# A change to a kernel

A Trainium2 kernel in raw Bass. Each change is traced through the code before it is run; then its result is given, and at the end why.

## The inputs

From the reference program:

~~~python
D_MODEL = 1024
BATCH = 1
SEQ = 256
DEPTH = 2
N_A_LAYERS = DEPTH // 2
N_B_LAYERS = DEPTH - N_A_LAYERS
RET_HEADS = 4
RET_QK_DIM = D_MODEL // RET_HEADS
RET_V_DIM = 2 * RET_QK_DIM
RET_CHUNK = 128
RET_THETA = 10000.0
RET_IN_WIDTH = 2 * RET_HEADS * RET_QK_DIM + 2 * RET_HEADS * RET_V_DIM
DIFF_HEADS = 8
DIFF_HEAD_DIM = D_MODEL // (2 * DIFF_HEADS)
DIFF_V_DIM = 2 * DIFF_HEAD_DIM
ROPE_THETA = 500000.0
ROPE_DIM = DIFF_HEAD_DIM // 4
Q_BLOCK = 128
PEER_HEADS = 8
PEER_N_KEYS = 128
PEER_N_EXPERTS = PEER_N_KEYS * PEER_N_KEYS
PEER_KEY_DIM = 256
PEER_TOPK = 16
PEER_CHUNK = 128
DN_ALPHA = (2 * DEPTH) ** 0.25
DN_BETA = (8 * DEPTH) ** -0.25
LN_EPS = 1e-5
DEPTH_2 = 1
CHUNK = 64
D_A = D_MODEL // 2
N_A = 64
H_A = D_A // N_A
LORA_W = max(32, int(round(1.8 * D_A ** 0.5 / 32)) * 32)
LORA_A = max(32, int(round(1.8 * D_A ** 0.5 / 32)) * 32)
LORA_G = max(32, int(round(0.6 * D_A ** 0.8 / 32)) * 32)
LNX_EPS = 64e-5
D_B = D_MODEL // 2
HD_B = 64
def setup_inputs(seed=0):
    out = dict(first_inputs(seed))
    for name, value in second_inputs(seed + 1).items():
        if name != "x":
            out[name + "_2"] = value
    return out
def setup_inputs(seed=0):
    import zlib
    import numpy as np
    out = dict(_drawn_inputs(seed))
    spreads = {}
    factors = {'diff_subln_g': 6.605,
     'rwkv_w_up_2': 8.0,
     'rwkv_a0_2': 5.395,
     'rwkv_k_k_2': 4.751,
     'rwkv_k_a_2': 3.59,
     'rwkv_lnx_g_2': 4.011,
     'rwkv_lnx_b_2': 8.0,
     'fox_q_norm_2': 7.01,
     'fox_k_norm_2': 7.829,
     'ffn2_norm_2': 3.04}
    for name, (base, spread) in spreads.items():
        noise = np.random.default_rng([zlib.crc32(name.encode()), seed]).standard_normal(out[name].shape)
        drawn = base * np.exp(spread * noise) if base else spread * noise
        out[name] = __import__('jax').numpy.asarray(drawn.astype(out[name].dtype))
    for name, factor in factors.items():
        out[name] = (out[name] * factor).astype(out[name].dtype)
    return out
~~~

## The kernel

This version passes the check below. Parts that the changes do not touch are left out, as marked.

~~~python
import math
from contextlib import ExitStack
import numpy as np
import concourse.bass as bass
from concourse import mybir
F32 = mybir.dt.float32
U32 = mybir.dt.uint32
FR = mybir.dt.float32r
ALU = mybir.AluOpType
ACT = mybir.ActivationFunctionType
AX = mybir.AxisListType.X
T = 256
DM = 1024
UNIT = 1024
NR = 4
NH = 3
# ... lines 17 to 43 left out
def weight_tiles():
    out = []
    def add(name, idx, by="V"):
        out.append((name, idx, by))
    def peer(l):
# ... lines 49 to 91 left out
TILE = {(name, idx): i for i, (name, idx, _) in enumerate(TILES)}
SPLIT = [i for i, (_, _, by) in enumerate(TILES) if by]
NTH = {i: m for m, i in enumerate(SPLIT)}
class Signal:
    def __init__(self, sem):
        self.sem, self.n, self.value = sem, 0, {}
    def done(self, ins, *name):
        ins.then_inc(self.sem, 1)
        self.n += 1
        if name:
            self.value[name] = self.n
    def also(self, *name):
        self.value[name] = self.n
# ... lines 105 to 110 left out
def b3(ap, shape, at):
    return ap.unsqueeze(at).broadcast_to(shape)
def as32(ap):
    return ap.bitcast(F32)
def program(nc, A, out):
    ctx = ExitStack()
    with ctx:
# ... lines 118 to 127 left out
        W, WF = both("W", 32768)
        ring = [sb(f"ring{i}", UNIT) for i in range(NR)]
        hi = [sbr(f"hi{i}", UNIT) for i in range(NH)]
        lo = [sbr(f"lo{i}", UNIT) for i in range(NH)]
# ... lines 132 to 138 left out
        nsel = sb("nsel", 256)[:, :]
        oht, ohr = both("oht", 2048)
        xT = xTr[:, :].rearrange("p (c t) -> p c t", c=8)
# ... lines 142 to 161 left out
            def parts(self, chunks, at=None):
                if at is not None:
                    self.top = at
                o = self.top
                self(chunks * 512)
                return WF[:, o:o + chunks * 512].rearrange("p (c t) -> p c t", c=chunks)
        mm = Signal(sem("s_matmul"))
# ... lines 169 to 178 left out
        def at(signal, *name):
            return signal.sem, 0 if counting[0] else signal.value[name]
        def low(i):
            return at(lo_p if TILES[i][2] == "P" else lo_v, i)
# ... lines 183 to 186 left out
        bank_of, held, before, emptied = {}, [None] * 8, {}, {}
        def ps(*name):
            return psum[bank_of[name]]
        def empties(signal, *name):
            emptied[name] = (signal.sem, signal.n)
        a_ = Area()
        tabs = a_(RT)
        R_CS, R_SC = tabs[:, 0:512], tabs[:, 512:1024]
        R_masks = tabs[:, 1024:].rearrange("p (h n) -> p h n", h=4)
        R_qk = [a_(512) for _ in range(2)]
        R_m1, R_m2, R_sT = a_(512), a_(512), a_(384)
        R_v, R_sg, R_yn = [[a_(512) for _ in range(2)] for _ in range(3)]
        R_st, R_mv, R_rr = a_(12), a_(4), a_(2)
        R_xq = [a_(512) for _ in range(2)]
        R_ygT = a_.parts(16)
        Wv = W[:, :].rearrange("p (a t) -> p a t", t=256)
        a_ = Area(PEER_A0 * 256)
        P_qT = a_(4096).rearrange("p (c t) -> p c t", c=16)
        P_sc = [a_(2048) for _ in range(2)]
        P_scw, P_cand, P_cw, P_s16, P_i16f = a_(2048), a_(2048), a_(256), a_(256), a_(256)
        P_topv, P_ev = a_(128), a_(128)
        P_jf = [a_(128) for _ in range(2)]
        P_ssum, P_rinv = a_(8), a_(8)
        P_picks = [[a_(128) for _ in range(3)] for _ in range(2)]
        P_i16u, P_posu, P_ju = a_(256).bitcast(U32), a_(128).bitcast(U32), a_(128).bitcast(U32)
        P_ut = [oht[:, 512:768], oht[:, 768:1024]]
        sv3 = selT[:, :].rearrange("p (z t) -> p z t", z=3)
# ... lines 214 to 224 left out
        for tt in range(2):
# ... lines 226 to 234 left out
        F_t1, F_t2, F_t3 = ([oht[:, o:o + 256], oht[:, o + 256:o + 512]] for o in (512, 1024, 1536))
# ... lines 236 to 241 left out
        M_U = [a_(514).rearrange("p (c t) -> p c t", c=2) for _ in range(2)]
        M_lgd, M_Lc, M_eP, M_eN, M_av, M_kk, M_kn, M_tmp = (a_(1024) for _ in range(8))
# ... lines 244 to 295 left out
        def j2(z):
            return z.rearrange("p (j t) -> p j t", j=2)
        def tok3(z, tt, c):
            return z[:, tt, c * 128:c * 128 + 128]
        def weave(parts):
            parts = list(parts)
            while parts:
# ... lines 303 to 319 stand in the diff
                k = turn.get(among, 0)
                turn[among] = k + 1
                b = among[k % len(among)]
                bank_of[name], before[name] = b, held[b]
                held[b] = name
                if before[name] is not None and not counting[0]:
                    pe.wait_ge(*emptied[before[name]])
                return psum[b]
            def parts(stage, src, nchunk, among=tuple(range(8))):
                for c in range(0, nchunk, 2):
                    b = bank(stage, "T", c, among=among)
                    for j in range(2):
# ... lines 332 to 348 stand in the diff
                    n = NTH[i] % NH
                    pe.wait_ge(*low(i))
                    if first:
                        pe.wait_ge(*at(dve, stage, "Tl", 2 * q))
                    for k in range(2):
                        for tt in range(2):
                            kk = q * 2 + k
                            xh = xT[:, kk, tt * 128:tt * 128 + 128]
                            xl = xT[:, kk, 256 + tt * 128:256 + tt * 128 + 128]
                            h, l = hi[n][:, k * 512:k * 512 + 512], lo[n][:, k * 512:k * 512 + 512]
# ... lines 359 to 365 left out
            def mat_out(name, tiles, lhs, ready, among=tuple(range(8))):
                bs = [bank(name, k, among=among) for k in range(4)]
                for k, i in enumerate(tiles):
                    v = lhs(k)
                    n = NTH[i] % NH
                    pe.wait_ge(*low(i))
                    for w in ready(k):
                        pe.wait_ge(*w)
                    for tt in range(2):
                        ah, al = v[:, tt * 128:tt * 128 + 128], v[:, 256 + tt * 128:256 + tt * 128 + 128]
                        for nh in range(2):
                            b = bs[tt * 2 + nh]
                            h, l = hi[n][:, nh * 512:nh * 512 + 512], lo[n][:, nh * 512:nh * 512 + 512]
                            pe.matmul(b, ah, h, start=k == 0, stop=False)
                            pe.matmul(b, ah, l, start=False, stop=False)
                            ins = pe.matmul(b, al, h, start=False, stop=k == len(tiles) - 1)
                    mm.done(ins, "eaten", i)
                mm.also(name, "out")
            def retention():
                pe.wait_ge(*loaded("first"))
                parts("x0", lambda tt, c: tok3(x, tt, c), 8)
# ... lines 387 to 397 stand in the diff
                    pe.wait_ge(*at(dve, "ret_rope", h, 1))
                    for c in range(2):
# ... lines 400 to 404 left out
                    for _ in mat_n([TILE["ret_vg", h * 8 + 4 + j] for j in range(4)], "x0", "ret_g", h):
# ... lines 406 to 412 left out
                pe.wait_ge(*at(dve, "ret_yn", 3))
                parts(("ret", 3), lambda tt, c: R_yn[tt][:, c * 128:c * 128 + 128], 4)
                mat_out("ret_out", [TILE["ret_out", i] for i in range(16)], lambda k: R_ygT[:, k, :],
                        lambda k: [at(dve, ("ret", 3), "Tl", 2)] if k == 0 else [])
# ... lines 417 to 426 stand in the diff
                    for g in range(4):
                        b = bank("peer_s", l, tt, g)
                        for j in range(4):
                            hp = g * 4 + j
                            o = (hp % 8) * 128
                            ins = pe.matmul(b[:, j * 128:j * 128 + 128], P_qT[:, hp, tt * 128:tt * 128 + 128],
                                            ring[kt[hp // 8] % NR][:, o:o + 128], start=True, stop=True)
# ... lines 434 to 448 stand in the diff
                    pe.wait_ge(*at(act, "hot", l, g))
                    pe.wait_ge(*at(dve, "hot", l, g))
# ... lines 451 to 456 left out
            def diff():
                pe.wait_ge(*at(dve, "norm", 0, 1))
                parts("diff", lambda tt, c: tok3(x, tt, c), 8)
                for z in range(3):
                    for nb in range(2):
                        for _ in mat_n([TILE[D_names[z], nb * 4 + j] for j in range(4)], "diff", "diff_p", z, nb,
                                       first=z + nb == 0):
# ... lines 464 to 470 left out
                def heads(tt, h0):
# ... lines 472 to 476 left out
                    for h in range(h0, h0 + 4):
# ... lines 478 to 492 left out
                        if h == h0:
                            ob = bank("diff_o", tt, h0, among=(4 + tt * 2 + h0 // 4,))
# ... lines 495 to 502 left out
                mat_out("diff_out", [TILE["diff_out", i] for i in range(8)], lambda k: D_oT[:, k, :],
                        lambda k: [at(dve, "diff_oT", "Tl", k)] if k % 2 == 0 else [])
# ... lines 505 to 512 stand in the diff
                pe.wait_ge(*at(dve, "rms", "mix"))
                parts("mix", lambda tt, c: tok3(M_xs, tt, c), 8)
                res = set()
                RW, FX, LATE = (0, 1, 2, 3), (4, 5, 6), (4, 5, 6, 7)
                def prod(name, lhs, rhs, g):
                    b = bank(*name, among=RW)
                    for j in range(4):
                        ins = pe.matmul(b[:, j * 128:j * 128 + 128], lhs(g * 4 + j), rhs(g * 4 + j), start=True, stop=True)
# ... lines 521 to 528 stand in the diff
                    pe.wait_ge(*at(act, "lora_in"))
                    pe.wait_ge(*loaded("lora"))
                    for c in range(0, 4, 2):
                        for name, wt, rows, chunk in (("w_up", M_upt, slice(0, 32), 12), ("a_up", M_upt, slice(32, 64), 12),
                                                      ("g_up", M_gpt, slice(0, 96), 13)):
                            b = bank(name, c, among=RW)
# ... lines 535 to 724 left out
                mat_out("w_out", [TILE["w_out", i] for i in range(8)], lambda k: M_mT[:, k, :],
                        lambda k: [at(dve, "mixT", "Tl", k)] if k % 2 == 0 else [])
            retention()
            peer(0)
            diff()
            peer(1)
# ... lines 731 to 740 stand in the diff
            def split(i):
                while todo[0] < len(SPLIT) and SPLIT[todo[0]] <= i:
                    m, j = todo[0], SPLIT[todo[0]]
                    a.wait_ge(*arrived(j))
                    if m >= NH:
# ... lines 746 to 760 stand in the diff
                    a.wait_ge(*at(mm, stage, "T", c))
                    if gain is None:
                        act.done(a.activation(dst[:, c:c + 2, 0:256], pv, ACT.Copy), stage, "Th", c)
                    else:
                        for j in range(2):
                            act.done(a.activation(dst[:, c + j, 0:256], pv[:, j, :], ACT.Identity, scale=pc(gain, c + j)),
                                     stage, "Th", c)
            def natural(stage, nchunk, dst):
                for c in range(2, nchunk, 4):
                    a.wait_ge(*at(mm, stage, "T", c))
                    act.done(a.activation(dst[:, c:c + 2, :], j2(ps(stage, "T", c)), ACT.Copy), stage, "Tn", c)
                    empties(act, stage, "T", c)
            def rms(stage, xs, after):
                a.wait_ge(*at(dve, *after))
                for tt in range(2):
                    act.done(a.activation(xs[:, tt, :], x[:, tt, :], ACT.Square, accum_out=rs_s[:, tt:tt + 1]), "squares", stage)
            def retention():
                parts("x0", 8, xT)
                for h in range(4):
# ... lines 780 to 788 stand in the diff
                        a.wait_ge(*at(mm, "ret_v", h))
                        act.done(a.activation(R_v[tt], ps("ret_v", h, tt), ACT.Copy), "ret_v", h, tt)
# ... lines 791 to 793 left out
                    for tt in range(2):
                        a.wait_ge(*at(mm, "ret_g", h))
                        if h:
                            a.wait_ge(*at(dve, "ret_yn", h - 1))
                        act.done(a.activation(R_sg[tt], ps("ret_g", h, tt), ACT.Silu), "ret_g", h, tt)
                        empties(act, "ret_g", h, tt)
                parts(("ret", 3), 4, R_ygT[:, 12:16, :])
                for i in range(16):
                    split(TILE["ret_out", i] + 2)
            def peer(l):
# ... lines 804 to 835 stand in the diff
                    for s in range(na):
                        act.done(a.activation(hot[:, s, 0, :], iota, ACT.Abs, bias=nsel[:, g * 4 + s:g * 4 + s + 1]))
                    for s in range(na):
                        a.wait_ge(act.sem, first + s + 1)
                        act.done(a.activation(hot[:, s, 0, :], hot[:, s, 0, :], ACT.Relu, bias=1.0, scale=-1.0), "hot", l, g)
                def prep(k):
                    a.wait_ge(*at(dve, "gated", l, 63))
                    if k >= 4:
                        a.wait_ge(*at(mm, "eaten", TILE["peer_v", l * 128 + k - 4]))
                    act.done(a.activation(P_prep[:, k % 4, 0:256], Wv[:, k, :], ACT.Copy), "prep", l, k)
# ... lines 846 to 855 left out
            def diff():
# ... lines 857 to 870 left out
                def heads(tt, h0):
# ... lines 872 to 884 left out
                    act.done(a.activation(D_o[:, tt, h0 * 128:h0 * 128 + 512], ps("diff_o", tt, h0), ACT.Copy), "diff_o", tt, h0)
# ... lines 886 to 890 left out
            def ffn(n, after):
                rms(("ffn", n), F_xs, after)
                parts(("ffn", n), 8, xT, f"ffn{n}")
                def cut(i):
                    a.wait_ge(*at(dve, "gated_h", n, i))
# ... lines 896 to 908 stand in the diff
            def mixer():
                rms("mix", M_xs, ("ffn", 1))
                parts("mix", 8, xT, "mix")
                res = set()
                def rwkv():
# ... lines 914 to 920 stand in the diff
                    act.done(a.activation(M_P[0:32, 12, :], M_P[0:32, 12, :], ACT.Tanh))
                    act.done(a.activation(M_P[0:96, 13, :], M_P[0:96, 13, :], ACT.Sigmoid), "lora_in")
                    yield
                    for c in range(0, 4, 2):
# ... lines 925 to 931 left out
                        act.done(a.activation(c4(M_gT)[:, c:c + 2, :], j2(ps("g_up", c)), ACT.Copy), "g_up", c)
# ... lines 933 to 1062 left out
            a.wait_ge(*at(dve, "ffn", 2))
            for tt in range(2):
                act.done(a.activation(S_xs[:, tt, :], x[:, tt, :], ACT.Square, accum_out=rs_s[:, tt:tt + 1]), "squares", "last")
        def vector_program(v):
            todo = [0]
            def step(fn, *args, name=()):
                if dve.n:
                    v.wait_ge(dve.sem, dve.n)
                dve.done(fn(*args), *name)
            def tt_(out, a, b, op, name=()):
                step(v.tensor_tensor, out, a, b, op, name=name)
            def ts_(out, a, s1, s2, op0, op1=None, name=()):
                if s2 is None:
                    step(v.tensor_scalar, out, a, s1, None, op0, name=name)
                else:
                    step(v.tensor_scalar, out, a, s1, s2, op0, op1, name=name)
            def stt_(out, a, s, b, op0, op1, name=()):
                step(v.scalar_tensor_tensor, out, a, s, b, op0, op1, name=name)
            def red_(out, a, op, name=()):
                step(v.tensor_reduce, out, a, AX, op, name=name)
            def split(i):
                while todo[0] < len(SPLIT) and SPLIT[todo[0]] <= i:
                    m, j = todo[0], SPLIT[todo[0]]
                    if TILES[j][2] == "V":
# ... lines 1087 to 1096 stand in the diff
                    v.wait_ge(*at(act, stage, "Th", c))
                    if gain is None:
                        tt_(dst[:, c:c + 2, 256:512], pv, as32(dst[:, c:c + 2, 0:256]), ALU.subtract, name=(stage, "Tl", c))
                    else:
                        for j in range(2):
                            stt_(dst[:, c + j, 256:512], pv[:, j, :], pc(gain, c + j), as32(dst[:, c + j, 0:256]),
                                 ALU.mult, ALU.subtract, name=(stage, "Tl", c))
                    empties(dve, stage, "T", c)
            def natural(stage, nchunk, dst):
                for c in range(0, nchunk, 4):
                    v.wait_ge(*at(mm, stage, "T", c))
                    step(v.tensor_copy, dst[:, c:c + 2, :], j2(ps(stage, "T", c)), name=(stage, "Tn", c))
# ... lines 1109 to 1127 left out
            def rms(stage, xs):
                v.wait_ge(*at(act, "squares", stage))
                rsqrt(rs_r, rs_s, 1.0 / DM, RMS_EPS, "rms", stage)
                for tt in range(2):
                    ts_(xs[:, tt, :], x[:, tt, :], rs_r[:, tt:tt + 1], None, ALU.mult, name=("rms", stage))
            def retention():
                parts("x0", 8, xT)
                for h in range(4):
# ... lines 1136 to 1147 stand in the diff
                        split(TILE["ret_vg", h * 8 + j] + 2)
                    v.wait_ge(*at(mm, "ret_s", h))
# ... lines 1150 to 1157 left out
                    rsqrt(R_rr, R_mv.rearrange("p (a s) -> p a s", a=2)[:, :, 1], 1.0, LN_EPS, "ret", h)
                    for tt in range(2):
                        ts_(R_yn[tt], ps("ret_y", h, tt), R_mv[:, tt * 2:tt * 2 + 1], R_rr[:, tt:tt + 1], ALU.subtract, ALU.mult)
                        empties(dve, "ret_y", h, tt)
                        v.wait_ge(*at(act, "ret_g", h, tt))
                        tt_(R_yn[tt], R_yn[tt], R_sg[tt], ALU.mult, name=("ret_yn", h))
                parts(("ret", 3), 4, R_ygT[:, 12:16, :])
                for i in range(16):
# ... lines 1166 to 1171 stand in the diff
                    for c in range(16):
                        o = c * 16
                        if c % 4 == 0:
                            v.wait_ge(*at(act, "peer_s", l, tt, c // 4))
# ... lines 1176 to 1255 stand in the diff
                                                 b3(sv3[:, 0, g * 4 + na:g * 4 + 4], [128, n, 128], 2), ALU.is_equal))
                        for s in range(np_, 4):
                            tk = g * 4 + s
                            dve.done(v.tensor_scalar(hot[:, s, 1, :], iota, sv3[:, 1, tk:tk + 1], sv3[:, 2, tk:tk + 1],
                                                     ALU.is_equal, ALU.mult), "hot", l, g)
                    if g >= 2:
                        q = g - 2
                        wg = Wv[:, :, q * 4:q * 4 + 4]
# ... lines 1264 to 1281 left out
            def diff():
# ... lines 1283 to 1339 left out
                for tt in range(2):
                    ov = D_o[:, tt, :].rearrange("p (h d) -> p h d", h=8)
                    tt_(ov, ov, b3(D_rr[:, tt, :], [128, 8, 128], 2), ALU.mult)
                    stt_(ov, ov, 1.0 - LAM_INIT, b3(D_sub, [128, 8, 128], 1), ALU.mult, ALU.mult, name=("diff_norm",))
# ... lines 1344 to 1347 left out
            def ffn(n):
                rms(("ffn", n), F_xs)
                parts(("ffn", n), 8, xT, f"ffn{n}")
                def cut(i):
                    v.wait_ge(*at(act, "hidden", n, i))
                    tt_(F_hid[:, i, 256:512], F_t2[i % 2], as32(F_hid[:, i, 0:256]), ALU.subtract, name=("hidden", n, i))
# ... lines 1354 to 1366 stand in the diff
                v.wait_ge(*at(mm, ("ffn_out", n), "out"))
                for k in range(4):
                    xv = x[:, k // 2, k % 2 * 512:k % 2 * 512 + 512]
                    stt_(xv, ps(("ffn_out", n), k), 0.5, xv, ALU.mult, ALU.add, name=("ffn", n))
                    empties(dve, ("ffn_out", n), k)
            def mixer():
# ... lines 1373 to 1379 stand in the diff
                r_, k_, v_ = M_P[:, 0:4, :], M_P[:, 4:8, :], M_P[:, 8:12, :]
                def mm4(m):
                    return b3(m, [128, 4, 128], 1)
                def mm8(m):
                    return b3(M_mkp[:, m * 64:m * 64 + 64], [128, 8, 64], 1)
                def flat(z):
                    return z.rearrange("p c t -> p (c t)")
                def rwkv():
                    for i in range(7):
# ... lines 1389 to 1395 stand in the diff
                                 name=("shift", i))
                        yield
                    res.add("shift")
# ... lines 1399 to 1401 left out
                    ts_(M_lgd, M_lgd, -math.exp(-0.5), None, ALU.mult)
# ... lines 1403 to 1611 left out
        def gpsimd_program(p):
# ... lines 1613 to 1630 left out
            def power(v, *name):
# ... lines 1632 to 1634 left out
                pool.done(p.tensor_tensor(v, v, mh.broadcast_to(shape) if len(shape) == 2 else b3(mh, shape, 1), ALU.pow),
                          "rsqrt", *name)
            def peer(l):
                for i in range(128):
                    split(TILE["peer_u", l * 128 + i] + 2)
                for g in range(64):
# ... lines 1641 to 1648 stand in the diff
                        tk = g * 4 + s
                        pool.done(p.tensor_scalar(hot[:, s, 1, :], iota, sv3[:, 1, tk:tk + 1], sv3[:, 2, tk:tk + 1],
# ... lines 1651 to 1654 left out
            def mixer_rwkv():
                for _ in range(7):
                    yield
                res.add("shift")
                for _ in range(5):
# ... lines 1660 to 1717 left out
            p.wait_ge(*at(dve, "mix", "Tl", 6))
# ... lines 1719 to 1724 left out
        def sync_program(sp):
            for i, (name, idx, _) in enumerate(TILES):
                if i >= NR:
                    j = i - NR
                    sp.wait_ge(*(low(j) if TILES[j][2] else at(mm, "eaten", j)))
# ... lines 1730 to 1800 left out
def layout(v):
# ... lines 1802 to 1839 left out
    lo = np.zeros((1024, 256), f)
    lo[:, 0:64] = win[:, 1536:1600]
    lo[:, 128:224] = win[:, 1600:1696]
    shift = np.concatenate([tiles_t(win[:, :1536]), tiles_t(lo)])
# ... lines 1844 to 1852 left out
        "ret_qk": np.concatenate(qk), "ret_vg": np.concatenate(vg), "ret_out": tiles_o(v["ret_w_out"][0]),
        "peer_q": np.concatenate([tiles_t(v["peer_w_q"][l]) for l in range(2)]),
        "peer_k": v["peer_subkeys"].reshape(2, 2, 8, 128, 128).transpose(0, 1, 4, 2, 3).reshape(4, 128, UNIT),
        "peer_u": np.concatenate([tiles_t(v["peer_u"][l].T)
                                  for l in range(2)]),
# ... lines 1858 to 1862 left out
        "in_shift": shift, "in_fox": tiles_n(fox[:, :1536]),
# ... lines 1864 to 1880 left out
~~~

## The check

Each version is built for the chip and then run in the instruction-level simulator with its race detector on. The run must end, and the outputs must be finite and agree with the reference within bounds. A version can fail by a data race, a semaphore race, a deadlock, NaN or inf, wrong values, a read of memory that it has not written, or a refusal by the build. The simulator fills memory that was never written with NaN and refuses most reads of bytes that still belong to an earlier tile. The race detector takes semaphore waits and drains, with what follows from them, as order. Queue order serves between TensorE's matmuls and transposes, except in the row-tile case below; on another engine it does not order a compute instruction's write after an earlier compute instruction's read, whatever the distance. It also counts as data races, when nothing orders them, two engines on one PSUM bank and 32-partition quadrant, reads included; two matmuls from different row tiles of one tiling mode into one bank and quadrant; and two Pool instructions in which different Q7 cores both read or both write the same 16 partitions, the cores being counted from each operand's start partition. A wait on an engine's compute instruction covers its earlier compute instructions. Most reads of SBUF or PSUM bytes last written under another tensor's name are refused, padding included.

## Change 1, to the kernel above

~~~diff
--- before.py
+++ after.py
@@ -303,17 +303,7 @@
                 for q in list(parts):
                     if next(q, "end") == "end":
                         parts.remove(q)
-        TOPK_STEPS = 68
-        def topk_tile(step):
-            steps = 0
-            for i in range(128):
-                steps += 1 + i % 2
-                if steps >= step:
-                    return i
-        def exp_tile(tt):
-            return topk_tile(TOPK_STEPS * tt + 54)
-        def pick_tile(tt):
-            return topk_tile(TOPK_STEPS * (tt + 1) + 1)
+        EXP_TILE, PICK_TILE = (22, 48), (30, 58)
         def tensor_program(pe):
             turn = {}
             def bank(*name, among=tuple(range(8))):
@@ -332,17 +322,21 @@
                         for tt in range(2):
                             ins = pe.transpose(b[:, j * 256 + tt * 128:j * 256 + tt * 128 + 128], src(tt, c + j), ident)
                     mm.done(ins, stage, "T", c)
-            def mat_t(i, stage, *name, among=tuple(range(8)), first=False):
+            def mat_t(tiles, stage, *name, among=tuple(range(8)), first=False):
                 b = bank(*name, among=among)
-                n = NTH[i] % NH
-                pe.wait_ge(*low(i))
-                for k in range(8):
-                    if first and k % 2 == 0:
-                        pe.wait_ge(*at(dve, stage, "Tl", k))
-                    pe.matmul(b, hi[n][:, k * 128:k * 128 + 128], xT[:, k, :], start=k == 0, stop=False)
-                    ins = pe.matmul(b[:, 0:256], lo[n][:, k * 128:k * 128 + 128], xT[:, k, 0:256], start=False, stop=k == 7)
-                mm.done(ins, *name)
-                mm.also("eaten", i)
+                for j, i in enumerate(tiles):
+                    n = NTH[i] % NH
+                    o = b[:, j * 256:j * 256 + 256]
+                    pe.wait_ge(*low(i))
+                    for k in range(8):
+                        if first and j == 0 and k % 2 == 0:
+                            pe.wait_ge(*at(dve, stage, "Tl", k))
+                        h, l = hi[n][:, k * 128:k * 128 + 128], lo[n][:, k * 128:k * 128 + 128]
+                        pe.matmul(o, h, xT[:, k, 0:256], start=k == 0, stop=False)
+                        pe.matmul(o, h, xT[:, k, 256:512], start=False, stop=False)
+                        ins = pe.matmul(o, l, xT[:, k, 0:256], start=False, stop=k == 7)
+                    mm.done(ins, "eaten", i)
+                mm.also(*name)
             def mat_n(tiles, stage, *name, among=tuple(range(8)), first=False):
                 bs = [bank(*name, tt, among=among) for tt in range(2)]
                 for q, i in enumerate(tiles):
@@ -387,11 +381,10 @@
                 q, k = R_qk
                 for h in range(4):
                     for z in range(2):
-                        for j in range(2):
-                            mat_t(TILE["ret_qk", (h * 2 + z) * 2 + j], "x0", "ret_qk", h, z, j, first=(h, z, j) == (0, 0, 0))
-                            if z and j == 0 and h:
-                                pe.wait_ge(*at(dve, "ret_yn", h - 1))
-                                parts(("ret", h - 1), lambda tt, c: R_yn[tt][:, c * 128:c * 128 + 128], 4)
+                        mat_t([TILE["ret_qk", (h * 2 + z) * 2 + j] for j in range(2)], "x0", "ret_qk", h, z, first=h + z == 0)
+                        if z and h:
+                            pe.wait_ge(*at(dve, "ret_yn", h - 1))
+                            parts(("ret", h - 1), lambda tt, c: R_yn[tt][:, c * 128:c * 128 + 128], 4)
                     for _ in mat_n([TILE["ret_vg", h * 8 + j] for j in range(4)], "x0", "ret_v", h):
                         pass
                     b = bank("ret_s", h)
@@ -417,10 +410,10 @@
             def peer(l):
                 pe.wait_ge(*at(dve, "norm", l, 0))
                 parts(("peer", l), lambda tt, c: tok3(x, tt, c), 8)
-                for i in range(16):
-                    mat_t(TILE["peer_q", l * 16 + i], ("peer", l), "peer_q", l, i, first=i == 0)
+                for i in range(0, 16, 2):
+                    mat_t([TILE["peer_q", l * 16 + i + j] for j in range(2)], ("peer", l), "peer_q", l, i, first=i == 0)
                 kt = [TILE["peer_k", l * 2 + j] for j in range(2)]
-                pe.wait_ge(*at(dve, "sum", "peer_q", l, 15))
+                pe.wait_ge(*at(dve, "peer_q", l, 14))
                 for i in kt:
                     pe.wait_ge(*arrived(i))
                 for tt in range(2):
@@ -434,15 +427,15 @@
                         mm.done(ins, "peer_s", l, tt, g)
                 for i in kt:
                     mm.also("eaten", i)
-                for i in range(128):
+                for i in range(0, 128, 2):
                     for tt in range(2):
-                        if i == pick_tile(tt):
+                        if i == PICK_TILE[tt]:
                             b = bank("peer_pick", l, tt)
                             pe.wait_ge(*at(dve, "picks", l, tt))
                             for z in range(3):
                                 ins = pe.transpose(b[:, z * 128:z * 128 + 128], P_picks[tt][z], ident)
                             mm.done(ins, "peer_pick", l, tt)
-                    mat_t(TILE["peer_u", l * 128 + i], None, "peer_u", l, i)
+                    mat_t([TILE["peer_u", l * 128 + i + j] for j in range(2)], None, "peer_u", l, i)
                 for g in range(64):
                     p = g % 4
                     b = bank("peer_g", l, g)
@@ -505,8 +498,8 @@
             def ffn(n):
                 pe.wait_ge(*at(dve, "rms", ("ffn", n)))
                 parts(("ffn", n), lambda tt, c: tok3(F_xs, tt, c), 8)
-                for i in range(44):
-                    mat_t(TILE[f"f{n}_13", i], ("ffn", n), "ffn", n, i, first=i == 0)
+                for i in range(22):
+                    mat_t([TILE[f"f{n}_13", 2 * i + j] for j in range(2)], ("ffn", n), "ffn", n, i, first=i == 0)
                 mat_out(("ffn_out", n), [TILE[f"f{n}_2", i] for i in range(22)], lambda k: F_hid[:, k, :],
                         lambda k: [at(dve, "hidden", n, 21)] if k == 0 else [])
             def mixer():
@@ -521,8 +514,7 @@
                     mm.done(ins, *name)
                 def rwkv():
                     for i in range(7):
-                        for j in range(2):
-                            mat_t(TILE["in_shift", 2 * i + j], "mix", "shift", i, j, among=RW, first=i + j == 0)
+                        mat_t([TILE["in_shift", 2 * i + j] for j in range(2)], "mix", "shift", i, among=RW, first=i == 0)
                         yield
                     res.add("shift")
                     yield
@@ -731,10 +723,8 @@
             ffn(1)
             mixer()
             ffn(2)
-        half_at = {}
         def scalar_program(a):
             todo = [0]
-            halves = []
             def step(*args, name=(), **kw):
                 a.wait_ge(act.sem, act.n)
                 act.done(a.activation(*args, **kw), *name)
@@ -746,15 +736,6 @@
                         a.wait_ge(*at(mm, "eaten", SPLIT[m - NH]))
                     hid.done(a.activation(hi[m % NH][:, :], ring[j % NR][:, :], ACT.Copy), j)
                     todo[0] += 1
-            def half(*name, places=(0, 256), base=None):
-                u = len(halves) % 2
-                base = oht if base is None else base
-                half_at[name] = base[:, places[u]:places[u] + 256]
-                a.wait_ge(*at(mm, *name))
-                if len(halves) >= 2:
-                    a.wait_ge(*at(dve, "sum", *halves[-2]))
-                act.done(a.activation(half_at[name], ps(*name)[:, 256:512], ACT.Copy), "half", *name)
-                halves.append(name)
             def parts(stage, nchunk, dst, gain=None):
                 for c in range(0, nchunk, 2):
                     pv = j2(ps(stage, "T", c))
@@ -780,9 +761,8 @@
                     for z in range(2):
                         for j in range(2):
                             split(TILE["ret_qk", (h * 2 + z) * 2 + j] + 2)
-                            half("ret_qk", h, z, j)
-                            if z and j == 0 and h:
-                                parts(("ret", h - 1), 4, R_ygT[:, h * 4 - 4:h * 4, :])
+                        if z and h:
+                            parts(("ret", h - 1), 4, R_ygT[:, h * 4 - 4:h * 4, :])
                     for j in range(4):
                         split(TILE["ret_vg", h * 8 + j] + 2)
                     for tt in range(2):
@@ -804,32 +784,33 @@
                 parts(("peer", l), 8, xT)
                 for i in range(16):
                     split(TILE["peer_q", l * 16 + i] + 2)
-                    half("peer_q", l, i)
                 for tt in range(2):
                     for g in range(4):
                         a.wait_ge(*at(mm, "peer_s", l, tt, g))
                         act.done(a.activation(P_sc[tt][:, g * 512:g * 512 + 512], ps("peer_s", l, tt, g), ACT.Copy), "peer_s", l, tt, g)
                         empties(act, "peer_s", l, tt, g)
                 def gelu(i):
-                    a.wait_ge(*at(dve, "sum", "peer_u", l, i))
-                    act.done(a.activation(Wv[:, i, :], P_ut[i % 2], ACT.Gelu_apprx_tanh), "gelu", l, i)
-                exps = {exp_tile(tt): tt for tt in range(2)}
+                    a.wait_ge(*at(mm, "peer_u", l, i))
+                    if i == 84:
+                        a.wait_ge(*at(dve, "picked", l, 1))
+                    act.done(a.activation(W[:, i * 256:i * 256 + 512], ps("peer_u", l, i), ACT.Gelu_apprx_tanh), "gelu", l, i)
+                    empties(act, "peer_u", l, i)
+                exps = {EXP_TILE[tt]: tt for tt in range(2)}
                 for i in range(128):
                     if i in exps:
                         a.wait_ge(*at(dve, "gate_in", l, exps[i]))
                         act.done(a.activation(P_ev, P_ev, ACT.Exp), "gate_exp", l, exps[i])
                     split(TILE["peer_u", l * 128 + i] + 2)
-                    half("peer_u", l, i)
-                    if i:
-                        gelu(i - 1)
-                gelu(127)
+                    if i % 2 == 0 and i:
+                        gelu(i - 2)
+                gelu(126)
                 for g in range(64):
                     p, na = g % 4, ACT_ONEHOTS[g % 4]
                     hot = P_oh[p]
                     if g < 4:
                         a.wait_ge(*at(dve, "picked", l, 1))
-                        a.wait_ge(*at(act, "gelu", l, 127))
-                        a.wait_ge(*at(mm, "peer_u", l, 127))
+                        a.wait_ge(*at(act, "gelu", l, 126))
+                        a.wait_ge(*at(mm, "peer_u", l, 126))
                     else:
                         a.wait_ge(*at(mm, "peer_g", l, g - 4))
                     first = act.n
@@ -896,13 +877,13 @@
                     act.done(a.activation(F_hid[:, i, 0:256], F_t2[i % 2], ACT.Copy), "hidden", n, i)
                 for i in range(22):
                     split(TILE[f"f{n}_13", 2 * i] + 2)
-                    half("ffn", n, 2 * i)
                     if i:
                         cut(i - 1)
                     split(TILE[f"f{n}_13", 2 * i + 1] + 2)
-                    half("ffn", n, 2 * i + 1)
-                    a.wait_ge(*at(dve, "sum", "ffn", n, 2 * i))
-                    act.done(a.activation(F_t3[i % 2], F_t1[i % 2], ACT.Silu), "silu", n, i)
+                    a.wait_ge(*at(mm, "ffn", n, i))
+                    if i >= 2:
+                        a.wait_ge(*at(dve, "gated_h", n, i - 2))
+                    act.done(a.activation(F_t3[i % 2], ps("ffn", n, i)[:, 0:256], ACT.Silu), "silu", n, i)
                 cut(21)
                 for i in range(22):
                     split(TILE[f"f{n}_2", i] + 2)
@@ -914,7 +895,14 @@
                     for i in range(7):
                         for j in range(2):
                             split(TILE["in_shift", 2 * i + j] + 2)
-                            half("shift", i, j, places=(512, 768), base=M_tmp)
+                        a.wait_ge(*at(mm, "shift", i))
+                        if i >= 2:
+                            a.wait_ge(*at(dve, "shift", i - 2))
+                        elif i == 0:
+                            a.wait_ge(*at(mm, "mix", "T", 6))
+                            a.wait_ge(*at(dve, "shift_zero"))
+                        act.done(a.activation(M_U[i % 2][:, :, 1:257], j2(ps("shift", i)), ACT.Copy), "shift", i)
+                        empties(act, "shift", i)
                         yield
                     res.add("shift")
                     a.wait_ge(*at(dve, "shift", 6))
@@ -1087,10 +1075,6 @@
                         v.wait_ge(*at(hid, j))
                         lo_v.done(v.tensor_tensor(lo[m % NH][:, :], ring[j % NR][:, :], as32(hi[m % NH][:, :]), ALU.subtract), j)
                     todo[0] += 1
-            def total(out, *name):
-                v.wait_ge(*at(act, "half", *name))
-                tt_(out, ps(*name)[:, 0:256], half_at[name], ALU.add, name=("sum", *name))
-                empties(dve, *name)
             def parts(stage, nchunk, dst, gain=None):
                 for c in range(0, nchunk, 2):
                     pv = j2(ps(stage, "T", c))
@@ -1136,12 +1120,13 @@
                     for z in range(2):
                         for j in range(2):
                             split(TILE["ret_qk", (h * 2 + z) * 2 + j] + 2)
-                            total(R_xq[z][:, j * 256:j * 256 + 256], "ret_qk", h, z, j)
-                            if z and j == 0 and h:
-                                parts(("ret", h - 1), 4, R_ygT[:, h * 4 - 4:h * 4, :])
+                        if z and h:
+                            parts(("ret", h - 1), 4, R_ygT[:, h * 4 - 4:h * 4, :])
                         v.wait_ge(*loaded("tables"))
-                        tt_(R_m1, R_xq[z], R_CS, ALU.mult)
-                        tt_(R_m2, R_xq[z], R_SC, ALU.mult)
+                        v.wait_ge(*at(mm, "ret_qk", h, z))
+                        tt_(R_m1, ps("ret_qk", h, z), R_CS, ALU.mult)
+                        tt_(R_m2, ps("ret_qk", h, z), R_SC, ALU.mult)
+                        empties(dve, "ret_qk", h, z)
                         tt_(R_qk[z][:, 0:256], R_m1[:, 0:256], R_m1[:, 256:512], ALU.subtract)
                         tt_(R_qk[z][:, 256:512], R_m2[:, 0:256], R_m2[:, 256:512], ALU.add, name=("ret_rope", h, z))
                     for j in range(4):
@@ -1166,6 +1151,12 @@
                     split(TILE["ret_out", i] + 2)
                 layer_norm("ret_out", 0, 0)
             def topk(l):
+                def picked(tt):
+                    v.wait_ge(*at(mm, "peer_pick", l, tt))
+                    b = ps("peer_pick", l, tt)
+                    step(v.tensor_copy, sv3[:, :, tt * 128:tt * 128 + 128], b[:, 0:384].rearrange("p (z t) -> p z t", z=3))
+                    ts_(nsel[:, tt * 128:tt * 128 + 128], b[:, 0:128], -1.0, None, ALU.mult, name=("picked", l, tt))
+                    empties(dve, "peer_pick", l, tt)
                 for tt in range(2):
                     s = P_sc[tt].rearrange("p (c n) -> p c n", c=16)
                     sw = P_scw.rearrange("p (c n) -> p c n", c=16)
@@ -1176,80 +1167,62 @@
                         step(v.max, P_s16[:, o:o + 8], s[:, c, :])
                         step(v.max_index, P_i16u[:, o:o + 8], P_s16[:, o:o + 8], s[:, c, :])
                         step(v.match_replace, sw[:, c, :], P_s16[:, o:o + 8], s[:, c, :], -3e38)
-                        yield
                         step(v.max, P_s16[:, o + 8:o + 16], sw[:, c, :])
                         step(v.max_index, P_i16u[:, o + 8:o + 16], P_s16[:, o + 8:o + 16], sw[:, c, :])
-                        yield
                     step(v.tensor_copy, P_i16f, P_i16u)
-                    yield
+                    if tt:
+                        picked(0)
                     sv = P_s16.rearrange("p (h z n) -> p h z n", h=8, z=2)
                     iv = P_i16f.rearrange("p (h z n) -> p h z n", h=8, z=2)
                     cd = P_cand.rearrange("p (h i j) -> p h i j", h=8, i=16)
-                    for h in range(8):
-                        tt_(cd[:, h], b3(sv[:, h, 0, :], [128, 16, 16], 2), b3(sv[:, h, 1, :], [128, 16, 16], 1), ALU.add)
-                        if h % 2:
-                            yield
+                    tt_(cd, b3(sv[:, :, 0, :], [128, 8, 16, 16], 3), b3(sv[:, :, 1, :], [128, 8, 16, 16], 2), ALU.add)
                     for h in range(8):
                         ch = P_cand[:, h * 256:h * 256 + 256]
                         o = h * 16
                         step(v.max, P_topv[:, o:o + 8], ch)
                         step(v.max_index, P_posu[:, o:o + 8], P_topv[:, o:o + 8], ch)
                         step(v.match_replace, P_cw, P_topv[:, o:o + 8], ch, -3e38)
-                        yield
                         step(v.max, P_topv[:, o + 8:o + 16], P_cw)
                         step(v.max_index, P_posu[:, o + 8:o + 16], P_topv[:, o + 8:o + 16], P_cw)
-                        yield
                     tv = P_topv.rearrange("p (h k) -> p h k", h=8)
                     e3 = P_ev.rearrange("p (h k) -> p h k", h=8)
                     tt_(e3, tv, tv[:, :, 0:1].broadcast_to([128, 8, 16]), ALU.subtract, name=("gate_in", l, tt))
-                    yield
-                    v.wait_ge(*at(act, "gate_exp", l, tt))
-                    red_(P_ssum, e3, ALU.add)
-                    step(v.reciprocal, P_rinv, P_ssum)
-                    tt_(P_picks[tt][2].rearrange("p (h k) -> p h k", h=8), e3, b3(P_rinv, [128, 8, 16], 2), ALU.mult)
                     for z in range(2):
                         if z == 0:
                             ts_(P_ju, P_posu, 4, None, ALU.logical_shift_right)
                         else:
                             ts_(P_ju, P_posu, 15, None, ALU.bitwise_and)
                         step(v.tensor_copy, P_jf[z], P_ju)
-                        yield
                         eq = P_cand.rearrange("p (k j) -> p k j", j=16)
                         tt_(eq, b3(P_jf[z], [128, 128, 16], 2), b3(iota[:, 0:16], [128, 128, 16], 1), ALU.is_equal)
-                        yield
-                        for h in range(8):
-                            eh = eq[:, h * 16:h * 16 + 16, :]
-                            tt_(eh, eh, b3(iv[:, h, z, :], [128, 16, 16], 1), ALU.mult)
-                            if h % 2:
-                                yield
-                        red_(P_picks[tt][z], eq, ALU.add, name=("picks", l, tt))
-                        yield
-                    v.wait_ge(*at(mm, "peer_pick", l, tt))
-                    b = ps("peer_pick", l, tt)
-                    step(v.tensor_copy, sv3[:, :, tt * 128:tt * 128 + 128], b[:, 0:384].rearrange("p (z t) -> p z t", z=3))
-                    ts_(nsel[:, tt * 128:tt * 128 + 128], b[:, 0:128], -1.0, None, ALU.mult, name=("picked", l, tt))
-                    empties(dve, "peer_pick", l, tt)
+                        eh = P_cand.rearrange("p (h k j) -> p h k j", h=8, k=16)
+                        tt_(eh, eh, b3(iv[:, :, z, :], [128, 8, 16, 16], 2), ALU.mult)
+                        red_(P_picks[tt][z], eq, ALU.add)
+                    v.wait_ge(*at(act, "gate_exp", l, tt))
+                    red_(P_ssum, e3, ALU.add)
+                    step(v.reciprocal, P_rinv, P_ssum)
+                    tt_(P_picks[tt][2].rearrange("p (h k) -> p h k", h=8), e3, b3(P_rinv, [128, 8, 16], 2), ALU.mult,
+                        name=("picks", l, tt))
+                picked(1)
             def peer(l):
                 parts(("peer", l), 8, xT)
                 for i in range(16):
                     split(TILE["peer_q", l * 16 + i] + 2)
-                    total(P_qT[:, i, :], "peer_q", l, i)
-                steps = topk(l)
+                    if i % 2:
+                        v.wait_ge(*at(mm, "peer_q", l, i - 1))
+                        step(v.tensor_copy, P_qT[:, i - 1:i + 1, :], j2(ps("peer_q", l, i - 1)), name=("peer_q", l, i - 1))
+                        empties(dve, "peer_q", l, i - 1)
+                topk(l)
                 for i in range(128):
-                    for _ in range(1 + i % 2):
-                        next(steps, "end")
                     split(TILE["peer_u", l * 128 + i] + 2)
-                    if i >= 2:
-                        v.wait_ge(*at(act, "gelu", l, i - 2))
-                    total(P_ut[i % 2], "peer_u", l, i)
                 for g in range(64 + 2):
                     if g < 64:
                         p, na, np_ = g % 4, ACT_ONEHOTS[g % 4], POOL_ONEHOTS[g % 4]
                         hot, n = P_oh[p], 4 - na
                         if g < 4:
                             v.wait_ge(*at(dve, "picked", l, 1))
-                            v.wait_ge(*at(act, "gelu", l, 127))
-                            v.wait_ge(*at(mm, "peer_u", l, 127))
+                            v.wait_ge(*at(act, "gelu", l, 126))
+                            v.wait_ge(*at(mm, "peer_u", l, 126))
                         else:
                             v.wait_ge(*at(mm, "peer_g", l, g - 4))
                         dve.done(v.tensor_tensor(hot[:, na:, 0, :], b3(iota, [128, n, 128], 1),
@@ -1354,13 +1327,12 @@
                 for i in range(22):
                     u = i % 2
                     split(TILE[f"f{n}_13", 2 * i] + 2)
-                    total(F_t1[u], "ffn", n, 2 * i)
                     if i:
                         cut(i - 1)
                     split(TILE[f"f{n}_13", 2 * i + 1] + 2)
-                    total(F_t2[u], "ffn", n, 2 * i + 1)
                     v.wait_ge(*at(act, "silu", n, i))
-                    tt_(F_t2[u], F_t2[u], F_t3[u], ALU.mult, name=("gated_h", n, i))
+                    tt_(F_t2[u], ps("ffn", n, i)[:, 256:512], F_t3[u], ALU.mult, name=("gated_h", n, i))
+                    empties(dve, "ffn", n, i)
                 cut(21)
                 for i in range(22):
                     split(TILE[f"f{n}_2", i] + 2)
@@ -1373,7 +1345,7 @@
                 rms("mix", M_xs)
                 parts("mix", 8, xT, "mix")
                 for i in range(2):
-                    step(v.memset, M_U[i][:, :, 0:1], 0.0)
+                    step(v.memset, M_U[i][:, :, 0:1], 0.0, name=("shift_zero",))
                 step(v.memset, M_rst, 1.0)
                 step(v.memset, M_rst.rearrange("p (u t) -> p u t", u=16)[:, :, 0:1], 0.0)
                 res = set()
@@ -1389,7 +1361,7 @@
                         u = M_U[i % 2]
                         for j in range(2):
                             split(TILE["in_shift", 2 * i + j] + 2)
-                            total(u[:, j, 1:257], "shift", i, j)
+                        v.wait_ge(*at(act, "shift", i))
                         tt_(M_dif, u[:, :, 0:256], u[:, :, 1:257], ALU.subtract)
                         for j in range(2):
                             stt_(M_P[:, 2 * i + j, :], M_dif[:, j, :], pc("mu", 2 * i + j), u[:, j, 1:257], ALU.mult, ALU.add,
@@ -1641,8 +1613,8 @@
                     hot = P_oh[g % 4]
                     if g < 4:
                         p.wait_ge(*at(dve, "picked", l, 1))
-                        p.wait_ge(*at(act, "gelu", l, 127))
-                        p.wait_ge(*at(mm, "peer_u", l, 127))
+                        p.wait_ge(*at(act, "gelu", l, 126))
+                        p.wait_ge(*at(mm, "peer_u", l, 126))
                     else:
                         p.wait_ge(*at(mm, "peer_g", l, g - 4))
                     for s in range(POOL_ONEHOTS[g % 4]):
~~~

### Trace

1. The hunks, in order.
- Step-count helpers become `EXP_TILE, PICK_TILE = (22, 48), (30, 58)`.
- `mat_t` takes a pair of tiles and puts each in half a bank, with three 256-column matmuls per k.
- PE callers change for `ret_qk`, `peer_q`, `peer_u`, `ffn` and `shift`; the `ret` transposes move after the pair.
- ACT loses `half` (scratch in `oht`, `M_tmp`). `gelu` reads PSUM and writes 512 columns of `W`, silu reads PSUM, and ACT fills `M_U`.
- DVE loses `total`. Rope, the `P_qT` copy and gating read PSUM. `topk` is no longer a generator and runs before the `peer_u` splits, with 4-D operands.
- `shift_zero` is named; tile 127 waits become 126, on Pool too.

2. Does the second group of a pair destroy the first? Tile 0 writes columns 0:256 (k=0 `start=True`, stop at k=7), then tile 1 writes 256:512. Its start clears the written bits of the bank. The Trainium skill's PSUM page says only bits are cleared, data stay, and bits matter only to later accumulation. Group 0 is complete by then. The three products h·xh, h·xl, l·xh equal the old sum of halves. Closed.

3. Are `hi`/`lo` released in time? `mm.done(ins, "eaten", i)` fires per tile, and ACT's split m waits for eaten of m-3. For a pair (0,1), tile 1 needs only splits reached by `+2`. For tiles 2i, 2i+1 in ffn, ACT and DVE both split through 2i+3 before ACT waits for `ffn` i and DVE for `silu` i. `mm.also(*name)` carries the second tile's count, so the reader sees both halves.

4. Retention, h=1, z=1: PE does tiles 2 and 3 of the head, then waits `ret_yn` 0 and transposes. ACT splits both, then `parts`; DVE splits both, `parts`, then rope. All agree on order. The `ret_qk` bank stays full across `parts`, which takes two further banks of eight, so no bank is asked for twice. `tt_(R_m1, ps(...), R_CS)` has one PSUM input, legal on VectorE. `R_qk` is rewritten after DVE waited on `ret_s` h-1. Closed.

5. `peer_q`: at i=1 DVE waits `("peer_q", l, 0)`, copies [128,2,256] into `P_qT`, then records that bank empty. At i=15 the name is 14, which PE awaits before peer_s. Counts match.

6. Do `gelu` writes hit live bytes? The P area sums to 4096 + 4096 + 4096 (scw, cand) + 768 + 256 + 256 + 16 + 768 + 512 = 14864 elements. W has 32768, so PEER_A0 is at most 69. `P_qT` is 16 slots; with PEER_A0=68 it spans 68 to 83 and `P_sc` begins at 84. `gelu(68)`..`gelu(82)` overwrite `P_qT`, whose PE reads ended before ACT's peer_s waits. `gelu(84)` waits for `picked` 1, after DVE's last read and PE's transposes. The last, 126, ends at 32256+512=32768. PEER_A0 itself is in unseen lines, but 84 fits 68.

7. The first `gelu(0)` writes W from 0. Among the old readers of `W` in layer 0: PE's mat_out (earlier in PE order) and DVE's tables. ACT's peer_s wait follows PE's wait on DVE `peer_q`, so both are covered. No `sum` wait is missed here.

8. Can `topk` up front deadlock? DVE runs tt=0 to `gate_in` 0, then at the end waits `gate_exp` 0. ACT reaches i=22 having split through tile 23 and done `gelu(18)`. PE reaches 30, needing tiles up to 29: ACT continues after the exp. The picks are awaited at 30; DVE's `picked(0)` comes after the tt=1 maxima. ACT stops at 48 for `gate_in` 1, having split through 49, beyond 29. PE stops at 58 for picks 1, which needs the exp at 48 only. ACT's `gelu(84)` comes at i=86, after PE's 58. No cycle among these.

9. One condition remains: the `lo` halves of `peer_u` tiles below 58 must not be DVE's, since DVE is inside `topk`. The assignment is in left-out lines. `gpsimd_program` has a split loop over all `peer_u` tiles, so Pool likely owns at least some of them. The printed lines show no V tile before 58, and the verdict cannot rest on one. It stays as the open risk.

10. Bank of `peer_pick`: taken at PE 30, reused eight allocations later, when PE waits `picked(0)`. DVE reaches it without any later PE tile. Closed.

11. Are the `topk` operands right? `cd` is [128,8,16,16]; one source gets a unit axis at 3, the other at 2, giving first+second sums as before. Three free dims fit the three 3-D patterns the Trainium skill names for tensor_tensor, partitions being counted separately. The `iv` multiply broadcasts at axis 2, matching k. `picks` is now named on the gate product, after both `red_` writes, with every step waiting for the previous. `P_ev` is read before tt=1 rewrites it.

12. Ffn: ACT silu reads columns 0:256 of the bank, and DVE reads 256:512 only after `silu` i, so no bank collision. `F_t3[i%2]` reuse waits `gated_h` i-2. `F_t2[u]` is rewritten by DVE after `cut(i-2)` waited for ACT's `hidden`. `empties` on DVE follows both readers.

13. Mixer: ACT writes `M_U[0][:, :, 1:257]` at i=0 after mm `mix` T 6, which follows ffn_out reads of `F_hid`, and after `shift_zero`, whose value is the second memset. i=1 follows on ACT. From i=2, `("shift", i-2)` covers both stt reads. Column 0 is never touched by ACT. DVE waits `act shift` i. RW banks rotate over four, freed by ACT. Closed.

14. Hot phase: tile 126's name has the count of tile 127's last matmul, and `gelu` 126 covers both slots. The three engines wait alike; nothing weaker than before.

15. Weighing: no fault follows from printed lines. The riskiest new access is `gelu` into `W` over the P area, closed by `a.wait_ge(*at(dve, "picked", l, 1))` at i=84. The riskiest order is `topk` ahead of the splits, a hang only if early `peer_u` tiles are DVE's. The forecast is that the version passes.

Verdict before the run: it passes the check (chance of passing: 80 in 100).

### Result

The version passed the check.

## Why change 1 passed

A near version deadlocked:

~~~text
DeadlockException: Deadlock detected!
simulate(): machine quiescent with 18 timeline(s) still parked — deadlock:
  core 0 I-16357: parked on SemWait { wait: SyncWait { sync_type: semaphore, id: 105, ant_name: Some("s_vector"), wait_mode: sem_ge_imm, wait_value: Some(385), wait_reg: None }, receive_overhead_ns: 12 }
  core 0 I-1836: parked on SemWait { wait: SyncWait { sync_type: semaphore, id: 101, ant_name: Some("s_hi"), wait_mode: sem_ge_imm, wait_value: Some(128), wait_reg: None }, receive_overhead_ns: 35 }
[cut]
~~~

From that version to this one:

~~~diff
--- before.py
+++ after.py
@@ -1152,4 +1152,10 @@
                 layer_norm("ret_out", 0, 0)
             def topk(l):
+                def picked(tt):
+                    v.wait_ge(*at(mm, "peer_pick", l, tt))
+                    b = ps("peer_pick", l, tt)
+                    step(v.tensor_copy, sv3[:, :, tt * 128:tt * 128 + 128], b[:, 0:384].rearrange("p (z t) -> p z t", z=3))
+                    ts_(nsel[:, tt * 128:tt * 128 + 128], b[:, 0:128], -1.0, None, ALU.mult, name=("picked", l, tt))
+                    empties(dve, "peer_pick", l, tt)
                 for tt in range(2):
                     s = P_sc[tt].rearrange("p (c n) -> p c n", c=16)
@@ -1165,4 +1171,6 @@
                         step(v.max_index, P_i16u[:, o + 8:o + 16], P_s16[:, o + 8:o + 16], sw[:, c, :])
                     step(v.tensor_copy, P_i16f, P_i16u)
+                    if tt:
+                        picked(0)
                     sv = P_s16.rearrange("p (h z n) -> p h z n", h=8, z=2)
                     iv = P_i16f.rearrange("p (h z n) -> p h z n", h=8, z=2)
@@ -1196,10 +1204,5 @@
                     tt_(P_picks[tt][2].rearrange("p (h k) -> p h k", h=8), e3, b3(P_rinv, [128, 8, 16], 2), ALU.mult,
                         name=("picks", l, tt))
-                for tt in range(2):
-                    v.wait_ge(*at(mm, "peer_pick", l, tt))
-                    b = ps("peer_pick", l, tt)
-                    step(v.tensor_copy, sv3[:, :, tt * 128:tt * 128 + 128], b[:, 0:384].rearrange("p (z t) -> p z t", z=3))
-                    ts_(nsel[:, tt * 128:tt * 128 + 128], b[:, 0:128], -1.0, None, ALU.mult, name=("picked", l, tt))
-                    empties(dve, "peer_pick", l, tt)
+                picked(1)
             def peer(l):
                 parts(("peer", l), 8, xT)
~~~

The easiest place to break is the bank of `peer_pick` 0. PE takes it at `PICK_TILE[0]` = 30. `peer_u` 30, 32, 34, 36, 38, 40 and 42 take the other seven, so `peer_u` 44 gets the same bank and stops at `pe.wait_ge(*emptied[before[name]])` until `picked(0)` has run. ACT gives the second exponential only at 48, and before that the split of tile 47 waits until PE has eaten tile 44.

In the near version both drains of `peer_pick` stood after the `tt` loop, behind `v.wait_ge(*at(act, "gate_exp", l, tt))` for `tt` = 1. DVE waited for ACT, ACT for PE, and PE for DVE. The message fits. The split tiles before `peer_u` are 16 + 32 + 16 + 16 = 80, taking `peer_k` as unsplit, so `s_hi` 128 is the hi part of `peer_u` 47 in layer 0. The `s_vector` 385 wait is likely PE's wait for the bank; the message does not name the engine.

Here `if tt: picked(0)` stands after the second tile's maxima, which need only the scores, and before `gate_in` 1. `picked(1)` stays last safely: its bank, taken at 58, is next wanted at `peer_u` 72, and the exponential at 48 is already past. The rule is the code's own bank rotation and waits.

On a chip. No chip run of this version is shown, and a pass in the simulator leaves that open.

The trace in hindsight. Step 10 decided it: the bank returns eight allocations later, and DVE drains it without needing a later PE tile. Step 8 found no cycle but left out that ACT reaches 48 only after PE has passed 44, which is where the near version stuck. Step 9 rested on the left-out assignment of `lo` tiles; the pass settles that no early `peer_u` tile depends on DVE in a way that hangs. Step 6 assumed `PEER_A0` = 68, and step 7 leaned on unseen earlier readers of `W`; the pass shows no race or wrong value there under the checker. The build also accepted the operands of step 11.

To carry over. When a multi-step computation is moved in one piece ahead of a loop, count bank allocations from each result it must drain to the bank's next use, and check that the drain does not sit behind a wait on an engine that needs that later use.
